# A change to a kernel

A Trainium2 kernel in raw Bass. Each change is traced through the code before it is run; then its result is given, and at the end why.

## The inputs

From the reference program:

~~~python
D_MODEL = 1024
BATCH = 1
SEQ = 512
DEPTH = 1
D_MIX = D_MODEL
D_A = D_MIX // 2
D_B = D_MIX - D_A
HEAD_A = 64
G_A = D_A // HEAD_A
HEAD_B = 64
H_B = D_B // HEAD_B
CHUNK = 128
DECAY_RANK = 64
ICLR_RANK = 64
LN_EPS = 1e-5
GN_EPS = 64e-5
ALPHA = (2 * DEPTH) ** 0.25
BETA = (8 * DEPTH) ** -0.25
N_COLS_A = 3 * D_A
N_COLS_B = 4 * D_B + DECAY_RANK + ICLR_RANK
N_COLS = N_COLS_A + N_COLS_B
DEPTH_2 = 2
CTX_LEN = 256
GRID_W = 64
N_MIXERS = 3
E_BRANCH = 2 * D_MODEL
MLA_HEADS = D_MODEL // 64
MLA_NOPE = 128
MLA_ROPE = 64
MLA_V = 128
MLA_WIDTH = MLA_HEADS * MLA_V
MLA_Q_RANK = D_MODEL // 4
MLA_KV_RANK = D_MODEL // 8
MLA_SPLITS = (MLA_Q_RANK, MLA_Q_RANK + MLA_KV_RANK, MLA_Q_RANK + MLA_KV_RANK + MLA_ROPE)
MLA_IN = MLA_Q_RANK + MLA_KV_RANK + MLA_ROPE + MLA_WIDTH
ROPE_BASE = 10000.0
Q_BLOCK = 128
S5_GROUP = 16
S5_GROUPS = E_BRANCH // S5_GROUP
S5_STATE = 64
S5_CHUNK = 128
DT_MIN = 0.001
DT_MAX = 0.1
CONV_WIDTH = 31
CONV_PAD = CONV_WIDTH // 2
def setup_inputs(seed=0):
    out = dict(first_inputs(seed))
    for name, value in second_inputs(seed + 1).items():
        if name != "x":
            out[name + "_2"] = value
    return out
def setup_inputs(seed=0):
    import zlib
    import numpy as np
    out = dict(_drawn_inputs(seed))
    spreads = {}
    factors = {'b_ada': 3.985,
     'ln_v_g': 8.0,
     'ln_v_b': 8.0,
     'b_spatial': 3.405,
     'w_up': 3.04,
     'k_k': 5.125,
     'k_a': 3.3,
     'gn_g': 7.695,
     'gn_b': 8.0,
     'ln_b': 2.761,
     'c_2': 2.767,
     'ctx_2': 8.0,
     'c_ctx_2': 8.0,
     'b_mod_2': 8.0,
     'mla_w_in_2': 2.946,
     'mla_q_norm_2': 8.0,
     'mla_kv_norm_2': 8.0,
     'mla_w_uq_2': 8.0,
     'mla_w_uk_2': 8.0,
     'mla_w_uv_2': 3.115,
     'mla_w_out_2': 3.155,
     's5_w_in_2': 4.412,
     's5_lam_re_2': 64.0,
     's5_lam_im_2': 64.0,
     's5_log_dt_2': 64.0,
     's5_b_re_2': 64.0,
     's5_b_im_2': 64.0,
     's5_c_re_2': 64.0,
     's5_c_im_2': 64.0,
     's5_d_2': 4.871,
     's5_w_glu_2': 4.421,
     's5_b_glu_2': 51.104,
     's5_w_out_2': 4.358}
    for name, (base, spread) in spreads.items():
        noise = np.random.default_rng([zlib.crc32(name.encode()), seed]).standard_normal(out[name].shape)
        drawn = base * np.exp(spread * noise) if base else spread * noise
        out[name] = __import__('jax').numpy.asarray(drawn.astype(out[name].dtype))
    for name, factor in factors.items():
        out[name] = (out[name] * factor).astype(out[name].dtype)
    return out
~~~

## The kernel

This version passes the check below. Parts that the changes do not touch are left out, as marked.

~~~python
import math
from contextlib import ExitStack
import numpy as np
import concourse.bass as bass
from concourse import mybir
ALU = mybir.AluOpType
ACT = mybir.ActivationFunctionType
AX = mybir.AxisListType
F32 = mybir.dt.float32
F32R = mybir.dt.float32r
P = 128
BANK = 512
D = 1024
KD = D // P
T = 512
CTX = 256
# ... lines 17 to 20 left out
HEAD = 64
NPAIR = D_B // P
CHUNK = 64
NCHUNK = T // CHUNK
W_IN_TILES = 29
IN_ORDER = [*range(4, 8), *range(0, 4), *range(8, W_IN_TILES)]
LEVELS = 5
# ... lines 28 to 34 left out
SOFTMAX_SCALE = (128 + 64) ** -0.5
GROUPS, STATE, GS = 128, 64, 16
PAIRS = GROUPS // 2
STEP = 8
C_LAT, C_CTX = T // STEP, CTX // STEP
C_ALL = C_CTX + C_LAT
SLOT = KD * P
RING = 6
# ... lines 43 to 49 stand in the diff
    ("c_2", KD), ("c_ctx_2", KD), ("b_mod_0", 3 * KD), ("b_mod_1", 3 * KD), ("ln_g_20", KD),
    ("ln_b_20", KD), ("ln_g_21", KD), ("ln_b_21", KD), ("q_norm", 2), ("kv_norm", 1),
# ... lines 52 to 57 left out
def constants():
    r = np.arange(P)
    row, col = r[:, None], r[None, :]
# ... lines 61 to 77 left out
    out["reset"] = np.tile((np.arange(T) % CHUNK != 0).astype(np.float32), (P, 1))
    pos = np.arange(T, dtype=np.float32)
    inv = (np.float32(10000.0) ** (-np.arange(16, dtype=np.float32) / np.float32(16))).astype(np.float32)
    ang_r = np.floor(pos / 64)[:, None] * inv
    ang_c = (pos % 64)[:, None] * inv
# ... lines 83 to 96 stand in the diff
    s += [("mla_in", i, SLOT, ("mla_in", i)) for i in range(4)]
    s += [("mla_in", i, SLOT, ("mla_in", i)) for i in range(4, 20)]
    s += [("mla_head", i, 768, ("head", i)) for i in range(HEADS)]
    s += [("mla_out", i, SLOT, ("mla_out", i)) for i in range(2 * KD)]
# ... lines 101 to 104 left out
class Count:
    def __init__(self, semaphore, table):
        self.semaphore, self.table, self.value = semaphore, table, 0
    def mark(self, *step):
        self.table[step] = (self.semaphore, self.value)
    def up(self, *step):
        self.value += 1
        if step:
            self.mark(*step)
        return self.value
def build(nc, io, known):
    stream = weight_stream()
    slot_of = {key: n for n, (_, _, _, key) in enumerate(stream)}
    memory = ExitStack()
    with memory:
        psum = memory.enter_context(nc.psum_tensor("psum", [P, 8, BANK], F32))
        pe_done = memory.enter_context(nc.semaphore("pe_done"))
        act_done = memory.enter_context(nc.semaphore("act_done"))
        dve_done = memory.enter_context(nc.semaphore("dve_done"))
        pool_done = memory.enter_context(nc.semaphore("pool_done"))
        done = {"pe": pe_done, "act": act_done, "dve": dve_done, "pool": pool_done}
        steps = {}
        pe_count, act_count = Count("pe", steps), Count("act", steps)
        dve_count, pool_count = Count("dve", steps), Count("pool", steps)
        def at(*step):
            who, count = known.get(step, ("pe", 1))
            return done[who], count
        small_loaded = memory.enter_context(nc.semaphore("small_loaded"))
        x_loaded = memory.enter_context(nc.semaphore("x_loaded"))
# ... lines 134 to 136 left out
        slot_loaded = [memory.enter_context(nc.semaphore(f"slot_loaded_{i}")) for i in range(RING)]
        s5_loaded = [memory.enter_context(nc.semaphore(f"s5_loaded_{i}")) for i in range(4)]
        lam_loaded = memory.enter_context(nc.semaphore("lam_loaded"))
        table_loaded = memory.enter_context(nc.semaphore("table_loaded"))
        lags_moved = [memory.enter_context(nc.semaphore(f"lags_moved_{i}")) for i in range(4)]
        def sb(stack, name, shape):
            return stack.enter_context(nc.sbuf_tensor(name, [P] + shape, F32))
        ring = sb(memory, "ring", [RING, SLOT])
        const = sb(memory, "const", [CONST_ROOM])
# ... lines 146 to 156 stand in the diff
                return const[:, n:n + CHUNK]
            n = MASKS.index(name)
# ... lines 159 to 164 stand in the diff
        def slot(key):
            return ring[:, slot_of[key] % RING, :]
        def tile_w(key, k, width=P):
            return slot(key)[:, k * width:(k + 1) * width]
        def need_slot(e, key):
            n = slot_of[key]
            e.wait_ge(slot_loaded[n % RING], 16 * (n // RING + 1))
        def bank(n, a=0, b=BANK):
            return psum[:, n, a:b]
        def flat(a, b):
            return psum[:, :, :].rearrange("p b n -> p (b n)")[:, a:b]
        def over(ap, n):
# ... lines 177 to 208 stand in the diff
                parts = [(flat(5 * BANK - CTX, 5 * BANK), 0, CTX), (flat(5 * BANK, 5 * BANK + T), CTX, T)]
            sums = flat(5 * BANK + T - tokens, 5 * BANK + T)
# ... lines 211 to 215 left out
                            ins = nc.tensor.matmul(o, mask("ones"), src[:, k, a:a + n],
                                                   start=(k == 0), stop=(k == KD - 1))
# ... lines 218 to 255 left out
        def split_weights(name, buffers, keys):
# ... lines 257 to 279 left out
            def pe_part(pe, u, out, values, first, last):
                pe.wait_ge(*at(name, "rest", u))
                for k in range(UNIT_K):
                    ks = slice(k * P, (k + 1) * P)
# ... lines 284 to 300 left out
        def start_dve(dve):
            for i, v in enumerate((LN_EPS, GN_EPS, NORM_EPS, 1e-12)):
                nc.vector.memset(eps[:, i:i + 1], v).then_inc(dve_done, 1)
# ... lines 304 to 351 stand in the diff
        uT = sb(gm, "uT", [4, T])
        gT = sb(gm, "gT", [4, T])
# ... lines 354 to 397 left out
        def project_dve(dve):
# ... lines 399 to 402 left out
            for i in range(17):
# ... lines 404 to 407 left out
                dst = rkvg[:, i, :] if i < 16 else wdad[:, :]
# ... lines 409 to 512 left out
        up = sb(rw, "up", [D_B])
# ... lines 514 to 537 left out
        def half(e):
            return slice(64 * e, 64 * e + 64)
# ... lines 540 to 545 left out
        def rwkv_start_dve(dve):
            nc.vector.tensor_scalar(kscale[:, 0, :], col("k_a"), -1.0, 1.0, ALU.mult, ALU.add).then_inc(dve_done, 1)
# ... lines 548 to 551 left out
        def rwkv_prep_pe(pe, q):
            if q == 0:
                pe.wait_ge(*at("tanh_wd"))
# ... lines 555 to 580 stand in the diff
                ins.then_inc(pe_done, 1)
                pe_count.up("rw", q, "turned", tt)
        def rwkv_prep_act(act, q):
# ... lines 584 to 586 left out
            nc.scalar.activation(a_cm[:, :], bank(0), ACT.Sigmoid, bias=col("w0", q)).then_inc(act_done, 1)
# ... lines 588 to 608 left out
        def rwkv_prep_dve(dve, q):
# ... lines 610 to 624 left out
            dve.wait_ge(dve_done, dve_count.up("rw", q, "G"))
            v.tensor_scalar(k_new[:, :], k_, col("k_k", q), None, ALU.mult).then_inc(dve_done, 1)
# ... lines 627 to 632 stand in the diff
            v.tensor_tensor(kk[:, :], k_new[:, :], tmp[:, :], ALU.mult).then_inc(dve_done, 1)
            dve.wait_ge(dve_done, dve_count.up())
            dve.wait_ge(*at("rw", q, "rate"))
            v.tensor_scalar(k_new[:, :], b_rate[:, :], col("k_a", q), kscale[:, 0, q:q + 1], ALU.mult, ALU.add).then_inc(dve_done, 1)
# ... lines 637 to 654 left out
            v.tensor_tensor(ke_cm[:, :], k_new[:, :], ke_cm[:, :], ALU.mult).then_inc(dve_done, 1)
# ... lines 656 to 662 stand in the diff
        def rwkv_unit_pe(pe, q):
# ... lines 664 to 692 left out
            for level in range(1, LEVELS + 1):
                last = level == LEVELS
# ... lines 695 to 713 left out
            for e in range(2):
                b = 4 * e + 1
                ZT, AKV = unit["ZT", e], unit["AKV", e]
                pe.wait_ge(*at("rw", q, "AKV_copied", e))
                pe.wait_ge(*at("rw", q, ("ZT", LEVELS), e))
                for tt in range(TT):
                    for part in range(2):
                        for odd in range(2):
                            h = half(odd)
                            src = tm[h, tt, 0, half(e)] if part == 0 else AKV[h, tt, :]
# ... lines 724 to 727 left out
            for e in range(2):
# ... lines 729 to 747 left out
                for tt in range(TT):
                    for odd in range(2):
                        rows = half(odd)
                        o = psum[half(e), 4 * odd, tt * HEAD:(tt + 1) * HEAD]
                        mm(o, W[rows, tt, 0:HEAD], tm[rows, tt, 1, half(e)], start=True, stop=True)
                    for part in range(2):
                        for odd in range(2):
                            rows = half(odd)
                            o = psum[half(e), 4 * odd, 256 + tt * HEAD:256 + (tt + 1) * HEAD]
                            lhs, rhs = ((tm[rows, tt, 1, half(e)], W[rows, tt, HEAD:P]),
                                        (tm[rows, tt, 2, half(e)], tm[rows, tt, 3, half(e)]))[part]
                            ins = mm(o, lhs, rhs, start=(part == 0), stop=(part == 1))
# ... lines 760 to 766 stand in the diff
                pe.wait_ge(*at("rw", q, "state_added", c))
                for e in range(2):
                    ins = mm(psum[half(e), 3 + 4 * odd, tt * CHUNK:(tt + 1) * CHUNK], states[half(e), c, :], r_read[half(e), cs],
# ... lines 770 to 773 left out
                if c < NCHUNK - 1:
                    for e in range(2):
                        ins = mm(psum[half(e), 5, c * HEAD:(c + 1) * HEAD], carry[half(e), c, :], states[half(e), c, :],
# ... lines 777 to 784 stand in the diff
                nc.scalar.activation(unit["AT", e][:, :, :], blocks(4 * e + 1), ACT.Copy).then_inc(act_done, 1)
                act.wait_ge(act_done, act_count.up("rw", q, "AT_copied", e))
            for level in range(1, LEVELS + 1):
                for e in range(2):
                    act.wait_ge(*at("rw", q, ("U", level), e))
                    nc.scalar.activation(unit["U", e][:, :, :], blocks(4 * e + 1), ACT.Copy).then_inc(act_done, 1)
                    act.wait_ge(act_done, act_count.up("rw", q, ("U_copied", level), e))
            for e in range(2):
                act.wait_ge(*at("rw", q, "AKV", e))
                nc.scalar.activation(unit["AKV", e][:, :, :], tt4(bank(4 * e, 0, 256)), ACT.Copy).then_inc(act_done, 1)
                act.wait_ge(act_done, act_count.up("rw", q, "AKV_copied", e))
            for e in range(2):
# ... lines 797 to 802 stand in the diff
                act.wait_ge(act_done, act_count.up("rw", q, "y_copied"))
# ... lines 804 to 814 left out
        def rwkv_unit_dve(dve, q):
# ... lines 816 to 863 left out
            for odd in range(2):
                v.tensor_tensor(carry[:, odd:NCHUNK:2, :], blocks(4 * odd), decay_eye[:, odd:NCHUNK:2, :],
                                ALU.add).then_inc(dve_done, 1)
                dve.wait_ge(dve_done, dve_count.up("rw", q, "carry"))
            for odd in range(2):
                v.tensor_copy(inject[:, odd:NCHUNK:2, :], tt4(bank(4 * odd, 256, 512))).then_inc(dve_done, 1)
# ... lines 870 to 872 left out
            for c in range(1, NCHUNK - 1):
                dve.wait_ge(*at("rw", q, "state_mm", c))
# ... lines 875 to 881 stand in the diff
                nc.tensor.matmul(bank(2 * (q % 2)), mask("block_ones"), rkvg[:, q, :], start=True, stop=True).then_inc(pe_done, 1)
                pe_count.up("gn", q, "sum")
                pe.wait_ge(*at("gn", q, "sq"))
                nc.tensor.matmul(bank(2 * (q % 2) + 1), mask("block_ones"), tmp[:, :], start=True, stop=True).then_inc(pe_done, 1)
                pe_count.up("gn", q, "ss")
        def group_norm_act(act):
            for q in range(NPAIR):
                act.wait_ge(*at("gn", q, "ss"))
                nc.scalar.activation(kk[:, :], bank(2 * (q % 2) + 1), ACT.Sqrt, bias=eps[:, 1:2], scale=1.0 / HEAD).then_inc(act_done, 1)
# ... lines 891 to 964 left out
        NPD = 2 * PAIRS
        power = sb(layers, "power", [2, NPD, STEP + 1])
        b_factor = sb(layers, "b_factor", [2, NPD])
        decay8 = sb(layers, "decay8", [NPD])
# ... lines 969 to 1016 left out
                        ins = nc.tensor.matmul(o, mask("ones"), sq3[:, 0, a:a + n], start=True, stop=True)
# ... lines 1018 to 1024 left out
                            ins = nc.tensor.matmul(o, mask("ones"), (sq3[:, 1, a:a + n], h2q[:, a:a + n])[i],
                                                   start=(i == 0), stop=(i == 1))
# ... lines 1027 to 1061 left out
            def tt(o, a, b, op):
                v.tensor_tensor(o, a, b, op).then_inc(dve_done, 1)
                dve.wait_ge(dve_done, dve_count.up())
# ... lines 1065 to 1442 left out
        s5 = ExitStack()
        TILE_PAIRS = PAIRS // KE
        TPD = 2 * TILE_PAIRS
        bc = sb(s5, "bc", [4, TPD, GS])
        b_bar = sb(s5, "b_bar", [2, 2, TPD, GS])
        b_bar_split = sb(s5, "b_bar_split", [2, TPD, 2, GS])
        c_pow = sb(s5, "c_pow", [2, 2, TPD, STEP + 1, GS])
# ... lines 1450 to 1457 stand in the diff
        skip = sb(s5, "skip", [PAIRS])
        eye = sb(s5, "eye", [GS])
        u_tm = ctxT[:, :, :].rearrange("p k t -> p (k t)").rearrange("p (b g s i) -> p b g s i", b=2, s=STEP, i=GS)
        b_bar = const[:, CONST_ROOM - 2 * TPD * GS:CONST_ROOM].rearrange("p (r t i) -> p r t i", r=2, i=GS)
        lags = const[:, 4 * P:4 * P + 2 * 4 * 240].rearrange("p (b g n) -> p b g n", b=2, n=240)
        mod_c, mod_s, zs = (dve_tmp[:, i * 4 * C_ALL:(i + 1) * 4 * C_ALL].rearrange("p (d r c) -> p d r c", d=2, r=2)
                            for i in range(3))
        def s5_start_dve(dve):
            v = nc.vector
            for k in range(KD):
                v.tensor_scalar(h3[:, k, :, 0:C_CTX], ctxT[:, k, :].rearrange("p (c s) -> p s c", s=STEP),
                                mods[1][:, KD + k, 0:1], mods[1][:, k, 0:1], ALU.mult, ALU.add).then_inc(dve_done, 1)
                dve.wait_ge(dve_done, dve_count.up())
# ... lines 1471 to 1476 stand in the diff
            dve.wait_ge(dve_done, dve_count.up())
        def tile_cols(m):
            return slice(m * TPD, (m + 1) * TPD)
        def b_bar_pool(pool, m):
            def tt(o, a, b, op, *key):
                nc.gpsimd.tensor_tensor(o, a, b, op).then_inc(pool_done, 1)
                pool.wait_ge(pool_done, pool_count.up(*key))
# ... lines 1484 to 1494 left out
        def b_pow_pool(pool, m):
            def tt(o, a, b, op, *key):
                nc.gpsimd.tensor_tensor(o, a, b, op).then_inc(pool_done, 1)
                pool.wait_ge(pool_done, pool_count.up(*key))
# ... lines 1499 to 1501 left out
            part = pool_tmp[:, :].rearrange("p (t s i) -> p t s i", t=TILE_PAIRS, s=STEP)
# ... lines 1503 to 1513 left out
        def c_pow_dve(dve, m, i):
# ... lines 1515 to 1522 left out
            part = dve_tmp[:, :].rearrange("p (t s i) -> p t s i", t=TPD, s=n)
# ... lines 1524 to 1580 left out
        def u_act(act, m, hf):
# ... lines 1582 to 1586 left out
            src = psum[0:C_ALL, hf, :].rearrange("p (s g i) -> p g s i", s=4, i=GS)
# ... lines 1588 to 1590 left out
        def b_split_act(act, m):
# ... lines 1592 to 1596 left out
            for e in range(2):
                nc.scalar.activation(b_bar_split[:, :, :, e, :], b_bar, ACT.Copy,
                                     scale=mask("block_ones")[:, 64 * e:64 * e + 1]).then_inc(act_done, 1)
# ... lines 1600 to 1617 left out
        def lags_dve(dve, m):
            if m >= KE:
                return
            rows = slice(0, 2 * GS)
            for hf in range(2):
# ... lines 1623 to 1625 left out
                src = psum[rows, 4, :].rearrange("p (g n) -> p g n", g=2)[:, :, 0:240]
# ... lines 1627 to 1637 left out
        def turn_pe(pe, n):
            m, pair = divmod(n, TILE_PAIRS)
# ... lines 1640 to 1656 left out
            for e in range(2):
                src = u_tm[0:C_ALL, m % 2, 2 * pair + e, :, :].rearrange("p s i -> p (s i)")
# ... lines 1659 to 1661 left out
        def turn_act(act, n):
            if n >= PAIRS:
                return
            act.wait_ge(*at("s5", "b_turned", n))
# ... lines 1666 to 1682 stand in the diff
            pe.wait_ge(*at("s5", "u_t", n))
            if n >= 1:
                pe.wait_ge(*at("s5", "x_read", n - 1))
            for d in range(2):
                for ri in range(2):
# ... lines 1688 to 1694 stand in the diff
            v = nc.vector
            m, pair = divmod(n, TILE_PAIRS)
            def tt(o, a, b, op, *key):
                v.tensor_tensor(o, a, b, op).then_inc(dve_done, 1)
                dve.wait_ge(dve_done, dve_count.up(*key))
            x = bank(6, 0, 4 * C_ALL).rearrange("p (d r c) -> p d r c", d=2, r=2)
# ... lines 1701 to 1725 stand in the diff
            if n >= 1:
                pe.wait_ge(*at("s5", "y_tm", n - 1))
# ... lines 1728 to 1739 stand in the diff
        def y_act(act, n):
            m, pair = divmod(n, TILE_PAIRS)
# ... lines 1742 to 1744 left out
            for e in range(2):
                g = 2 * pair + e
                nc.scalar.activation(y_tm[0:C_LAT, :, g * GS:(g + 1) * GS],
                                     psum[0:C_LAT, 5 + 2 * e, 0:P].rearrange("p (t i) -> p t i", i=GS), ACT.Copy).then_inc(act_done, 1)
# ... lines 1749 to 1783 left out
        def s5_act(act):
            u_act(act, 0, 0)
# ... lines 1786 to 1795 stand in the diff
                        u_act(act, m + 1, 0)
                    if pair == 2:
# ... lines 1798 to 1942 left out
        def output_sync(sp):
            for k in range(KD):
                sp.wait_ge(*at("ln3", "out", k))
                sp.dma_start(io["out"][:, k, :], z3[:, k, :]).then_inc(stored, 16)
            sp.wait_ge(stored, 16 * KD)
# ... lines 1948 to 1963 stand in the diff
                        sp.dma_start(up[64 * e2:64 * e2 + 64, :], io["up"][64 * e2:64 * e2 + 64, :]).then_inc(gmlp_loaded, 16)
                if n == slot_of[("mla_in", 4)]:
                    sp.wait_ge(*at("end", "first_block", "dve"))
                    sp.wait_ge(*at("end", "first_block", "pe"))
                    sp.wait_ge(*at("end", "first_block", "act"))
                    sp.dma_start(ctxT[:, :, :], io["ctxT"]).then_inc(ctx_loaded, 16)
                    sp.dma_start(lam, io["lam"]).then_inc(lam_loaded, 16)
# ... lines 1971 to 1978 left out
                        sp.wait_ge(*at("s5", "b_bar", tile))
                        sp.wait_ge(*at("s5", "c_pow", tile))
                        sp.dma_start(bc[:, :, :, :], io["bc"][tile + 1]).then_inc(table_loaded, 16)
                    sp.wait_ge(*at("s5", "lag", tile))
# ... lines 1983 to 1987 left out
                        sp.wait_ge(*at("s5", "y", TILE_PAIRS * (tile - 1) - 1))
# ... lines 1989 to 2051 left out
        def _(dve):
# ... lines 2053 to 2080 left out
            glu_dve(dve)
            s5_out_dve(dve)
# ... lines 2083 to 2088 stand in the diff
            for q in range(NPAIR):
                rwkv_unit_pool(pool, q)
            phase_end(pool, pool_count, "rwkv")
# ... lines 2092 to 2109 left out
    return np.concatenate([w, b, a, d, c], axis=-1)
# ... lines 2111 to 2127 left out
    o["w_ada"] = tiles(i["w_ada"], KD)
# ... lines 2129 to 2156 left out
OUT_SHAPE = (P, KD, T)
def program(nc, shapes, known):
    io = {name: nc.dram_tensor(f"in_{name}", shape, F32, kind="ExternalInput").ap() for name, shape in shapes.items()}
    io["lags"] = nc.dram_tensor("lags", (2, GS, 8, 240), F32, kind="Internal").ap()
    io["out"] = nc.dram_tensor("outT", OUT_SHAPE, F32, kind="ExternalOutput").ap()
# ... lines 2162 to 2173 left out
~~~

## The check

Each version is built for the chip and then run in the instruction-level simulator with its race detector on. The run must end, and the outputs must be finite and agree with the reference within bounds. A version can fail by a data race, a semaphore race, a deadlock, NaN or inf, wrong values, a read of memory that it has not written, or a refusal by the build. The simulator fills memory that was never written with NaN and refuses most reads of bytes that still belong to an earlier tile. The race detector takes semaphore waits and drains, with what follows from them, as order. Queue order serves between TensorE's matmuls and transposes, except in the row-tile case below; on another engine it does not order a compute instruction's write after an earlier compute instruction's read, whatever the distance. It also counts as data races, when nothing orders them, two engines on one PSUM bank and 32-partition quadrant, reads included; two matmuls from different row tiles of one tiling mode into one bank and quadrant; and two Pool instructions in which different Q7 cores both read or both write the same 16 partitions, the cores being counted from each operand's start partition. A wait on an engine's compute instruction covers its earlier compute instructions. Most reads of SBUF or PSUM bytes last written under another tensor's name are refused, padding included.

## Change 1, to the kernel above

~~~diff
--- before.py
+++ after.py
@@ -43,7 +43,7 @@
 MASKS = ["ident", "ones", "block_ones", "dup"]
 CHUNK_MASKS = ["diag2_lower", "diag2_upper", "incl_upper", "strict_upper",
                "level1", "level2", "level3", "level4", "level5"]
-TABLES = {"reset": T, "rope": T}
+TABLES = {"reset": T, "rope": T, "pick": 8}
 COLUMNS = [
     ("c", KD), ("b_ada", 3 * KD), ("mu_b", 17), ("w0", NPAIR), ("a0", NPAIR), ("k_k", NPAIR),
     ("k_a", NPAIR), ("r_k", NPAIR), ("gn_g", NPAIR), ("gn_b", NPAIR), ("ln_g", KD), ("ln_b", KD),
@@ -83,14 +83,21 @@
     ang = np.concatenate([ang_r, ang_r, ang_c, ang_c], axis=-1).astype(np.float32)
     sign = np.repeat(np.array([-1, 1, -1, 1], np.float32), 16)
     out["rope"] = np.concatenate([np.cos(ang).T, (np.sin(ang) * sign).T]).astype(np.float32)
+    out["pick"] = ((row // 32 == np.arange(8)[None, :] // 2) & (row % 32 == np.arange(8)[None, :] % 2)).astype(np.float32)
     return np.ascontiguousarray(np.concatenate([out[k] for k in MASKS + CHUNK_MASKS + list(TABLES)], axis=1))
 N_MASKS = len(MASKS) * P + len(CHUNK_MASKS) * CHUNK
 N_CONST = N_MASKS + sum(TABLES.values())
 N_LAGS, N_B_BAR = 2 * 8 * 240 // 2, 2 * 8 * GS
 CONST_ROOM = max(N_CONST, len(MASKS) * P + N_LAGS + N_B_BAR)
+FOUR = 4
+VECTOR_BATCHES = [[("ada", i) for i in (2 * n, 2 * n + 1, KD + 2 * n, KD + 2 * n + 1)] for n in range(4)]
+VECTOR_BATCHES += [[("ada", 2 * KD + FOUR * n + j) for j in range(FOUR)] for n in range(2)]
+VECTOR_BATCHES += [[(f"mod{layer}", FOUR * n + j) for j in range(FOUR)] for layer in range(2) for n in range(6)]
+FIRST_GATE, FIRST_MOD = 4, 6
 def weight_stream():
-    s = [("w_ada", i, SLOT, ("ada", i)) for i in range(3 * KD)]
+    s = [("w_ada", i, SLOT, key) for batch in VECTOR_BATCHES[:4] for key in batch for i in (key[1],)]
     s += [("w_in", i, SLOT, ("in", i)) for i in IN_ORDER]
+    s += [("w_ada", i, SLOT, ("ada", i)) for i in range(2 * KD, 3 * KD)]
     s += [("w_mod_0", i, SLOT, ("mod0", i)) for i in range(3 * KD)]
     s += [("w_mod_1", i, SLOT, ("mod1", i)) for i in range(3 * KD)]
     s += [("w_out", i, SLOT, ("out", i)) for i in range(KD)]
@@ -146,11 +153,9 @@
         cols = sb(memory, "cols", [N_COLUMNS])
         xT = sb(memory, "xT", [KD, T])
         eps = sb(memory, "eps", [4])
-        misc = sb(memory, "misc", [18 * KD])
+        misc = sb(memory, "misc", [15 * KD])
         ada = misc[:, 0:3 * KD]
         mods = [misc[:, (3 + 6 * i) * KD:(9 + 6 * i) * KD].rearrange("p (i v) -> p i v", v=2) for i in range(2)]
-        vec2 = misc[:, 15 * KD:17 * KD].rearrange("p (i v) -> p i v", v=2)
-        silu_c = misc[:, 17 * KD:18 * KD].unsqueeze(2)
         def mask(name):
             if name in CHUNK_MASKS:
                 n = len(MASKS) * P + CHUNK_MASKS.index(name) * CHUNK
@@ -159,6 +164,7 @@
             return const[:, n * P:(n + 1) * P]
         reset = const[:, N_MASKS:N_MASKS + T]
         rope = const[:, N_MASKS + T:N_MASKS + 2 * T]
+        pick = const[:, N_MASKS + 2 * T:N_MASKS + 2 * T + 8]
         def col(name, i=None):
             a, n = COLUMN_AT[name]
             return cols[:, a:a + n] if i is None else cols[:, a + i:a + i + 1]
@@ -177,32 +183,38 @@
             return ap.unsqueeze(1).broadcast_to([P, n, ap.shape[-1]])
         def along(ap, n):
             return ap.unsqueeze(2).broadcast_to([P, ap.shape[-1], n])
-        MOD_BATCH = 2 * 3 * KD // (2 * NPAIR)
-        def mod_batch(n):
-            layer, first_tile = divmod(n * MOD_BATCH, 3 * KD)
-            return layer, range(first_tile, first_tile + MOD_BATCH)
-        def mod2_pe(pe, n, bank_no, a, b):
-            layer, batch = mod_batch(n)
-            for j in range(a, b):
-                key = (f"mod{layer}", batch[j])
-                need_slot(pe, key)
-                for k in range(KD):
-                    ins = nc.tensor.matmul(bank(bank_no, 2 * j, 2 * j + 2), tile_w(key, k), vec2[:, k, :],
+        first = ExitStack()
+        vectors = sb(first, "vectors", [2, KD, 32])
+        vec_row = sb(first, "vec_row", [4, P])
+        def rows_pe(pe, n, out, ks=range(KD)):
+            batch = VECTOR_BATCHES[n]
+            if ks[0] == 0:
+                for key in batch:
+                    need_slot(pe, key)
+            for k in ks:
+                for j, key in enumerate(batch):
+                    ins = nc.tensor.matmul(out[32 * j:32 * j + 32, :], vectors[:, min(n // FIRST_MOD, 1), k, :], tile_w(key, k),
                                            start=(k == 0), stop=(k == KD - 1))
+            if ks[-1] == KD - 1:
                 ins.then_inc(pe_done, 1)
-                pe_count.up("free", slot_of[key])
-                pe_count.mark("mod2", n, "turned")
-        def mod2_dve(dve, n, bank_no):
-            layer, batch = mod_batch(n)
-            a, b = batch[0], batch[-1] + 1
-            dve.wait_ge(*at("mod2", n, "turned"))
-            nc.vector.tensor_tensor(mods[layer][:, a:b, :], bank(bank_no, 0, 2 * MOD_BATCH).rearrange("p (i v) -> p i v", v=2),
-                                    along(col(f"b_mod_{layer}")[:, a:b], 2), ALU.add).then_inc(dve_done, 1)
-            dve.wait_ge(dve_done, dve_count.up("mod2", n, "added"))
-            if b == 3 * KD:
-                nc.vector.tensor_scalar(mods[layer][:, KD:2 * KD, :], mods[layer][:, KD:2 * KD, :], 1.0, None,
-                                        ALU.add).then_inc(dve_done, 1)
-                dve.wait_ge(dve_done, dve_count.up("mod2", n, "added"))
+                pe_count.up("vec", n, "rows")
+                for key in batch:
+                    pe_count.mark("free", slot_of[key])
+        def turn_rows_pe(pe, n, row, out):
+            pe.wait_ge(*at("vec", n, "copied"))
+            nc.tensor.matmul(out, vec_row[:, row, :], pick, start=True, stop=True).then_inc(pe_done, 1)
+            pe_count.up("vec", n, "turned")
+        def add_rows_dve(dve, n, src):
+            layer, part = divmod(n - FIRST_MOD, 6)
+            a = FOUR * part
+            dst, bias = mods[layer][:, a:a + FOUR, :], along(col(f"b_mod_{layer}")[:, a:a + FOUR], 2)
+            dve.wait_ge(*at("vec", n, "turned"))
+            src = src.rearrange("p (i v) -> p i v", v=2)
+            if part in (2, 3):
+                nc.vector.scalar_tensor_tensor(out=dst, in0=src, scalar=1.0, in1=bias, op0=ALU.add, op1=ALU.add).then_inc(dve_done, 1)
+            else:
+                nc.vector.tensor_tensor(dst, src, bias, ALU.add).then_inc(dve_done, 1)
+            dve.wait_ge(dve_done, dve_count.up("vec", n, "added"))
         def layer_norm_cm(name, z, tokens, sq, stat, gain, shift, eps_col, outs):
             parts = [(flat(5 * BANK, 5 * BANK + T), 0, T)]
             if tokens > T:
@@ -304,48 +316,51 @@
                 dve.wait_ge(dve_done, dve_count.up())
             dve.wait_ge(small_loaded, 32)
             dve_count.mark("eps")
-        first = ExitStack()
         hT = sb(first, "hT", [KD, T])
-        ada_row = hT[:, 0:6, :].rearrange("p k t -> p (k t)")
+        def vectors_pool(pool):
+            nc.gpsimd.memset(vectors[:, :, :, :], 0.0).then_inc(pool_done, 1)
+            pool_count.up("vectors_zero")
         def ada_act(act):
-            act.wait_ge(small_loaded, 32)
-            nc.scalar.activation(silu_c[:, :, 0], col("c"), ACT.Silu).then_inc(act_done, 1)
-            act.wait_ge(act_done, act_count.up())
-            for i, name in enumerate(("c_ctx_2", "c_2")):
-                nc.scalar.activation(vec2[:, :, i], col(name), ACT.Silu).then_inc(act_done, 1)
-                act.wait_ge(act_done, act_count.up("vectors"))
+            act.wait_ge(small_loaded, 16)
+            act.wait_ge(*at("vectors_zero"))
+            for dst, name in ((vectors[:, 0, :, 0], "c"), (vectors[:, 1, :, 0], "c_ctx_2"), (vectors[:, 1, :, 1], "c_2")):
+                nc.scalar.activation(dst, col(name), ACT.Silu).then_inc(act_done, 1)
+                act_count.up("vectors", name)
         def ada_pe(pe):
-            pe.wait_ge(*at("vectors"))
-            for i in range(3 * KD):
-                need_slot(pe, ("ada", i))
-                for k in range(KD):
-                    ins = nc.tensor.matmul(psum[0:1, i // 4, (i % 4) * P:(i % 4 + 1) * P], silu_c[:, k, :],
-                                           tile_w(("ada", i), k), start=(k == 0), stop=(k == KD - 1))
-                ins.then_inc(pe_done, 1)
-                pe_count.up("free", slot_of[("ada", i)])
-                pe_count.mark("ada", "sum", i)
-            for n in range(6):
-                pe.wait_ge(*at("ada", "row", n))
-                for i in range(4 * n, 4 * n + 4):
-                    ins = nc.tensor.matmul(bank(7, i, i + 1), ada_row[0:1, i * P:(i + 1) * P], mask("ones")[0:1, 0:1],
-                                           start=True, stop=True)
-            ins.then_inc(pe_done, 1)
-            pe_count.up("ada", "turned")
+            pe.wait_ge(*at("vectors", "c"))
+            pe.wait_ge(small_loaded, 32)
+            for n in range(4):
+                rows_pe(pe, n, bank(n, 0, P))
+                turn_rows_pe(pe, n, n, bank(4 + n, 0, 8))
         def ada_dve(dve):
-            for n in range(6):
-                dve.wait_ge(*at("ada", "sum", 4 * n + 3))
-                nc.vector.tensor_copy(ada_row[0:1, n * BANK:(n + 1) * BANK], psum[0:1, n, :]).then_inc(dve_done, 1)
-                dve.wait_ge(dve_done, dve_count.up("ada", "row", n))
-            dve.wait_ge(*at("ada", "turned"))
-            nc.vector.tensor_tensor(ada, bank(7, 0, 3 * KD), col("b_ada"), ALU.add).then_inc(dve_done, 1)
-            dve.wait_ge(dve_done, dve_count.up())
-            nc.vector.tensor_scalar(ada[:, KD:2 * KD], ada[:, KD:2 * KD], 1.0, None, ALU.add).then_inc(dve_done, 1)
-            dve.wait_ge(dve_done, dve_count.up())
-            dve.wait_ge(x_loaded, 16)
-            for k in range(KD):
-                nc.vector.tensor_scalar(hT[:, k, :], xT[:, k, :], ada[:, KD + k:KD + k + 1],
-                                        ada[:, k:k + 1], ALU.mult, ALU.add).then_inc(dve_done, 1)
-                dve.wait_ge(dve_done, dve_count.up("hT", k))
+            for n in range(4):
+                dve.wait_ge(*at("vec", n, "rows"))
+                nc.vector.tensor_copy(vec_row[:, n, :], bank(n, 0, P)).then_inc(dve_done, 1)
+                dve_count.up("vec", n, "copied")
+                shift, scale = (slice(i * KD + 2 * n, i * KD + 2 * n + 2) for i in range(2))
+                dve.wait_ge(*at("vec", n, "turned"))
+                nc.vector.tensor_tensor(ada[:, shift], bank(4 + n, 0, 4)[:, 0:4:2], col("b_ada")[:, shift],
+                                        ALU.add).then_inc(dve_done, 1)
+                dve_count.up()
+                nc.vector.scalar_tensor_tensor(out=ada[:, scale], in0=bank(4 + n, 4, 8)[:, 0:4:2], scalar=1.0,
+                                               in1=col("b_ada")[:, scale], op0=ALU.add, op1=ALU.add).then_inc(dve_done, 1)
+                dve.wait_ge(dve_done, dve_count.up())
+                dve.wait_ge(x_loaded, 16)
+                for k in (2 * n, 2 * n + 1):
+                    nc.vector.tensor_scalar(hT[:, k, :], xT[:, k, :], ada[:, KD + k:KD + k + 1],
+                                            ada[:, k:k + 1], ALU.mult, ALU.add).then_inc(dve_done, 1)
+                    dve_count.up("hT", k)
+        def gate_dve(dve):
+            dve.wait_ge(*at("vec", FIRST_MOD, "turned"))
+            for n in range(2):
+                gate = slice(2 * KD + FOUR * n, 2 * KD + FOUR * n + FOUR)
+                nc.vector.tensor_tensor(ada[:, gate], turned_rows(n)[:, 0:8:2], col("b_ada")[:, gate], ALU.add).then_inc(dve_done, 1)
+                dve.wait_ge(dve_done, dve_count.up("vec", FIRST_GATE + n, "added"))
+        def turned_rows(i):
+            return bank(7, 3 * P + 8 * i, 3 * P + 8 * i + 8)
+        def prep_batches(q):
+            first_mod = FIRST_MOD + 3 * q
+            return (FIRST_GATE, FIRST_GATE + 1, first_mod) if q == 0 else (first_mod,)
         rkvg = sb(first, "rkvg", [16, T])
         wdad = sb(first, "wdad", [T])
         gm = ExitStack()
@@ -555,26 +570,28 @@
                 pe.wait_ge(gmlp_loaded, 16 * 6)
             cs = slice(q * P, (q + 1) * P)
             if q > 0:
-                pe.wait_ge(*at("mod2", 2 * q - 1, "added"))
+                pe.wait_ge(*at("vec", FIRST_MOD + 3 * q - 1, "added"))
                 pe.wait_ge(*at("rw", q - 1, "y_copied"))
                 pe.wait_ge(*at("rw", q - 1, "state_added", NCHUNK - 1))
             nc.tensor.matmul(bank(0), up[0:64, cs], wdad[0:64, :], start=True, stop=True).then_inc(pe_done, 1)
             pe_count.up("rw", q, "w_raw")
             nc.tensor.matmul(bank(1), up[64:128, cs], wdad[64:128, :], start=True, stop=True).then_inc(pe_done, 1)
             pe_count.up("rw", q, "a_raw")
-            mod2_pe(pe, 2 * q, 7, 0, 1)
+            for i, n in enumerate(prep_batches(q)):
+                rows_pe(pe, n, bank(7, i * P, (i + 1) * P))
             pe.wait_ge(*at("rw", q, "k_sq"))
             nc.tensor.matmul(bank(2), mask("block_ones"), tmp[:, :], start=True, stop=True).then_inc(pe_done, 1)
             pe_count.up("rw", q, "k_ss")
-            mod2_pe(pe, 2 * q, 7, 1, MOD_BATCH - 1)
+            for i, n in enumerate(prep_batches(q)):
+                turn_rows_pe(pe, n, i, turned_rows(i))
             pe.wait_ge(*at("rw", q, "rk"))
             nc.tensor.matmul(bank(3), mask("block_ones"), tmp[:, :], start=True, stop=True).then_inc(pe_done, 1)
             pe_count.up("rw", q, "rk_sum")
-            mod2_pe(pe, 2 * q, 7, MOD_BATCH - 1, MOD_BATCH)
             pe.wait_ge(*at("rw", q, "operands"))
             for tt in range(TT):
                 if tt == TT - 1:
-                    pe.wait_ge(*at("mod2", 2 * q, "added"))
+                    for n in prep_batches(q):
+                        pe.wait_ge(*at("vec", n, "added"))
                 ts = slice(tt * P, (tt + 1) * P)
                 for n, src in enumerate((a_cm[:, ts], be_cm[:, ts], ke_cm[:, ts], rkvg[:, 8 + q, ts])):
                     ins = nc.tensor.transpose(bank(4 + tt, n * P, (n + 1) * P), src, mask("ident"))
@@ -627,6 +644,12 @@
             dve.wait_ge(dve_done, dve_count.up())
             v.tensor_tensor(tmp[:, :], k_new[:, :], k_new[:, :], ALU.mult).then_inc(dve_done, 1)
             dve.wait_ge(dve_done, dve_count.up("rw", q, "k_sq"))
+            batches = prep_batches(q)
+            dve.wait_ge(*at("vec", batches[-1], "rows"))
+            v.tensor_copy(vec_row[:, 0:len(batches), :], bank(7, 0, len(batches) * P).rearrange("p (i c) -> p i c", c=P)).then_inc(dve_done, 1)
+            dve_count.up()
+            for n in batches:
+                dve_count.mark("vec", n, "copied")
             dve.wait_ge(*at("rw", q, "k_norm"))
             v.reciprocal(tmp[:, :], kk[:, :]).then_inc(dve_done, 1)
             dve.wait_ge(dve_done, dve_count.up())
@@ -656,7 +679,9 @@
             dve.wait_ge(dve_done, dve_count.up())
             v.tensor_tensor(r_, r_, g_cm[:, :], ALU.mult).then_inc(dve_done, 1)
             dve.wait_ge(dve_done, dve_count.up("rw", q, "operands"))
-            mod2_dve(dve, 2 * q, 7)
+            if q == 0:
+                gate_dve(dve)
+            add_rows_dve(dve, FIRST_MOD + 3 * q, turned_rows(len(prep_batches(q)) - 1))
             dve.wait_ge(*at("rw", q, "rk_sum"))
             v.tensor_tensor(k_, bank(3), v_, ALU.mult).then_inc(dve_done, 1)
             dve.wait_ge(dve_done, dve_count.up("rw", q, "bonus"))
@@ -760,7 +785,8 @@
                 ins.then_inc(pe_done, 1)
                 pe_count.up("rw", q, "chunks", e)
             pe_count.mark("rw", q, "unit_mm")
-            mod2_pe(pe, 2 * q + 1, 1, 0, 1)
+            loop_batches = (FIRST_MOD + 3 * q + 1, FIRST_MOD + 3 * q + 2)
+            rows_pe(pe, loop_batches[0], bank(1, 0, P))
             for c in range(1, NCHUNK):
                 tt, odd = divmod(c, 2)
                 cs = slice(c * CHUNK, (c + 1) * CHUNK)
@@ -777,8 +803,10 @@
                                  start=True, stop=True)
                     ins.then_inc(pe_done, 1)
                     pe_count.up("rw", q, "state_mm", c)
-                if c < MOD_BATCH:
-                    mod2_pe(pe, 2 * q + 1, 1, c, c + 1)
+                if c <= 4:
+                    rows_pe(pe, loop_batches[1], bank(6, 0, P), range(2 * c - 2, 2 * c))
+                if c >= 5 and c < NCHUNK - 1:
+                    turn_rows_pe(pe, loop_batches[c - 5], 3 if c == 5 else 0, bank(1 if c == 5 else 6, P, P + 8))
         def rwkv_unit_act(act, q):
             for e in range(2):
                 act.wait_ge(*at("rw", q, "AT"))
@@ -797,6 +825,11 @@
                 act.wait_ge(*at("rw", q, "W", e))
                 nc.scalar.activation(unit["W", e][:, :, :], tt4(bank(4 * e + 1)), ACT.Copy).then_inc(act_done, 1)
                 act.wait_ge(act_done, act_count.up("rw", q, "W_copied", e))
+            for i in range(2):
+                n = FIRST_MOD + 3 * q + 1 + i
+                act.wait_ge(*at("vec", n, "rows"))
+                nc.scalar.activation(vec_row[:, (3, 0)[i], :], bank((1, 6)[i], 0, P), ACT.Copy).then_inc(act_done, 1)
+                act_count.up("vec", n, "copied")
             act.wait_ge(*at("rw", q, "y"))
             for odd in range(2):
                 nc.scalar.activation(by_parity(rkvg[:, q, :], odd), blocks(3 + 4 * odd), ACT.Copy).then_inc(act_done, 1)
@@ -875,7 +908,8 @@
                 v.tensor_tensor(states[:, c + 1, :], bank(5, c * HEAD, (c + 1) * HEAD), inject[:, c, :],
                                 ALU.add).then_inc(dve_done, 1)
                 dve.wait_ge(dve_done, dve_count.up("rw", q, "state_added", c + 1))
-            mod2_dve(dve, 2 * q + 1, 1)
+            for i in range(2):
+                add_rows_dve(dve, FIRST_MOD + 3 * q + 1 + i, bank((1, 6)[i], P, P + 8))
         def group_norm_pe(pe):
             for q in range(NPAIR):
                 pe.wait_ge(*at("rw", q, "y_copied"))
@@ -1450,8 +1484,9 @@
         b_pow = sb(s5, "b_pow", [2, 2, TPD, STEP, GS])
         pool_tmp = sb(s5, "pool_tmp", [512])
         table = sb(s5, "table", [2, 2, TPD, C_ALL])
+        decay = sb(s5, "decay", [4, C_ALL])
         b_pow_t = sb(s5, "b_pow_t", [2, 4, P])
-        u_t = sb(s5, "u_t", [2, 2, 2, C_ALL])
+        u_t = sb(s5, "u_t", [2, 2, C_CTX + C_ALL])
         x_in = sb(s5, "x_in", [2, 2, 2, C_LAT])
         lag_m = sb(s5, "lag_m", [2, 2 * TILE_PAIRS, P])
         y_tm = sb(s5, "y_tm", [STEP, P])
@@ -1471,6 +1506,8 @@
                 v.tensor_scalar(h3[:, k, :, C_CTX:C_ALL], xT[:, k, :].rearrange("p (c s) -> p s c", s=STEP),
                                 mods[1][:, KD + k, 1:2], mods[1][:, k, 1:2], ALU.mult, ALU.add).then_inc(dve_done, 1)
                 dve.wait_ge(dve_done, dve_count.up("h3", k))
+            v.memset(decay[:, :, 0:1], 0.0).then_inc(dve_done, 1)
+            dve.wait_ge(dve_done, dve_count.up())
             dve.wait_ge(small_loaded, 48)
             v.tensor_tensor(eye[0:2 * GS, :], mask("ident")[0:2 * GS, 0:GS], mask("ident")[0:2 * GS, GS:2 * GS],
                             ALU.add).then_inc(dve_done, 1)
@@ -1666,17 +1703,27 @@
             if n >= 2:
                 act.wait_ge(*at("s5", "x", n - 2))
             nc.scalar.activation(b_pow_t[:, n % 2, :, :], bank(2).rearrange("p (j c) -> p j c", j=4), ACT.Copy).then_inc(act_done, 1)
-            act.wait_ge(act_done, act_count.up("s5", "b_pow_t", n))
+            act_count.up("s5", "b_pow_t", n)
             act.wait_ge(*at("s5", "u_turned", n))
             if n >= 2:
                 act.wait_ge(*at("s5", "y", n - 2))
             src = bank(3, 0, 2 * C_ALL).rearrange("p (e c) -> p e c", e=2)
-            nc.scalar.activation(u_t[:, n % 2, 0, :, :], src, ACT.Copy).then_inc(act_done, 1)
-            act.wait_ge(act_done, act_count.up())
-            nc.scalar.activation(u_t[:, n % 2, 1, :, 0:C_CTX], src[:, :, C_CTX - 1::-1], ACT.Copy).then_inc(act_done, 1)
-            act.wait_ge(act_done, act_count.up())
-            nc.scalar.activation(u_t[:, n % 2, 1, :, C_CTX:C_ALL], src[:, :, C_ALL - 1:C_CTX - 1:-1], ACT.Copy).then_inc(act_done, 1)
-            act.wait_ge(act_done, act_count.up("s5", "u_t", n))
+            nc.scalar.activation(u_t[:, n % 2, :, 0:C_ALL], src, ACT.Copy).then_inc(act_done, 1)
+            act_count.up()
+            nc.scalar.activation(u_t[:, n % 2, :, C_ALL:C_ALL + C_CTX], src[:, :, 0:C_CTX], ACT.Copy).then_inc(act_done, 1)
+            act_count.up("s5", "u_t", n)
+        def decay_act(act, n):
+            if n >= PAIRS:
+                return
+            if n >= 1:
+                act.wait_ge(*at("s5", "scanned", n - 1))
+            for d in range(2):
+                nc.scalar.activation(decay[:, 2 * d:2 * d + 2, 1:C_ALL], over(mask("ones")[:, 1:C_ALL], 2), ACT.Copy,
+                                     scale=decay8[:, 2 * n + d:2 * n + d + 1]).then_inc(act_done, 1)
+                act_count.up("s5", "decay", n)
+        def u_seq(n, d, e):
+            last = C_CTX + C_ALL - 1
+            return u_t[:, n % 2, e, 0:C_ALL] if d == 0 else u_t[:, n % 2, e, last:last - C_ALL:-1]
         def x_pe(pe, n):
             if n >= PAIRS:
                 return
@@ -1688,7 +1735,7 @@
                     j = 2 * d + ri
                     for e in range(2):
                         ins = nc.tensor.matmul(psum[half(e), 6, j * C_ALL:(j + 1) * C_ALL],
-                                               b_pow_t[:, n % 2, j, half(e)], u_t[:, n % 2, d, e, :], start=True, stop=True)
+                                               b_pow_t[:, n % 2, j, half(e)], u_seq(n, d, e), start=True, stop=True)
             ins.then_inc(pe_done, 1)
             pe_count.up("s5", "x", n)
         def state_dve(dve, n):
@@ -1701,25 +1748,30 @@
             both_parts = lambda i, a, b: (table[:, m % 2, i, 2 * pair:2 * pair + 2, a:b].unsqueeze(2)
                                           .broadcast_to([P, 2, 2, b - a]))
             dve.wait_ge(*at("s5", "x", n))
-            tt(mod_c, x, both_parts(0, 0, C_ALL), ALU.mult)
+            v.tensor_tensor(mod_c, x, both_parts(0, 0, C_ALL), ALU.mult).then_inc(dve_done, 1)
+            dve_count.up()
             tt(mod_s, x, both_parts(1, 0, C_ALL), ALU.mult, "s5", "x_read", n)
-            tt(mod_c[:, :, 0, :], mod_c[:, :, 0, :], mod_s[:, :, 1, :], ALU.add)
+            v.tensor_tensor(mod_c[:, :, 0, :], mod_c[:, :, 0, :], mod_s[:, :, 1, :], ALU.add).then_inc(dve_done, 1)
+            dve_count.up()
             tt(mod_c[:, :, 1, :], mod_c[:, :, 1, :], mod_s[:, :, 0, :], ALU.subtract)
-            for d in range(2):
-                decay = decay8[:, 2 * n + d:2 * n + d + 1].broadcast_to([P, C_ALL])
-                for ri in range(2):
-                    v.tensor_tensor_scan(zs[:, d, ri, :], decay, mod_c[:, d, ri, :], 0.0, ALU.mult, ALU.add).then_inc(dve_done, 1)
-                    dve.wait_ge(dve_done, dve_count.up())
+            dve.wait_ge(*at("s5", "decay", n))
+            flat3 = lambda ap: ap.rearrange("p d r c -> p (d r c)")
+            v.tensor_tensor_scan(flat3(zs), decay[:, :, :].rearrange("p j c -> p (j c)"), flat3(mod_c), 0.0,
+                                 ALU.mult, ALU.add).then_inc(dve_done, 1)
+            dve.wait_ge(dve_done, dve_count.up("s5", "scanned", n))
             a, b = C_CTX - 1, C_ALL - 1
-            tt(mod_c[:, :, :, 0:C_LAT], zs[:, :, :, a:b], both_parts(0, a, b), ALU.mult)
+            v.tensor_tensor(mod_c[:, :, :, 0:C_LAT], zs[:, :, :, a:b], both_parts(0, a, b), ALU.mult).then_inc(dve_done, 1)
+            dve_count.up()
             tt(mod_s[:, :, :, 0:C_LAT], zs[:, :, :, a:b], both_parts(1, a, b), ALU.mult)
             if n >= 2:
                 dve.wait_ge(*at("s5", "y", n - 2))
             for d in range(2):
                 for ri, op in enumerate((ALU.subtract, ALU.add)):
                     o = x_in[:, n % 2, d, ri, :]
-                    o = o if d == 0 else o[:, ::-1]
-                    tt(o, mod_c[:, d, ri, 0:C_LAT], mod_s[:, d, 1 - ri, 0:C_LAT], op, "s5", "x_in", n)
+                    v.tensor_tensor(o if d == 0 else o[:, ::-1], mod_c[:, d, ri, 0:C_LAT], mod_s[:, d, 1 - ri, 0:C_LAT],
+                                    op).then_inc(dve_done, 1)
+                    dve_count.up("s5", "x_in", n)
+            dve.wait_ge(*at("s5", "x_in", n))
         def y_pe(pe, n):
             m, pair = divmod(n, TILE_PAIRS)
             pe.wait_ge(*at("s5", "x_in", n))
@@ -1728,12 +1780,13 @@
             if pair == 0:
                 pe.wait_ge(lags_moved[2 + m % 2], 16 * 8 * (m // 2 + 1))
             cp = c_pow[:, m % 2, :, :, :, :]
+            out = [psum[0:C_LAT, 5 + 2 * e, 0:P] for e in range(2)]
             for e in range(2):
-                o = psum[0:C_LAT, 5 + 2 * e, 0:P]
-                nc.tensor.matmul(o, u_t[:, n % 2, 0, e, C_CTX:C_ALL], lag_m[:, m % 2, 2 * pair + e, :], start=True, stop=False)
-                for d, lo in ((0, 1), (1, 0)):
-                    for ri in range(2):
-                        ins = nc.tensor.matmul(o, x_in[half(e), n % 2, d, ri, :], cp[half(e), ri, 2 * pair + d, lo:lo + STEP, :],
+                nc.tensor.matmul(out[e], u_t[:, n % 2, e, C_CTX:C_ALL], lag_m[:, m % 2, 2 * pair + e, :], start=True, stop=False)
+            for d, lo in ((0, 1), (1, 0)):
+                for ri in range(2):
+                    for e in range(2):
+                        ins = nc.tensor.matmul(out[e], x_in[half(e), n % 2, d, ri, :], cp[half(e), ri, 2 * pair + d, lo:lo + STEP, :],
                                                start=False, stop=(d == 1 and ri == 1))
             ins.then_inc(pe_done, 1)
             pe_count.up("s5", "y", n)
@@ -1786,10 +1839,12 @@
             u_act(act, 0, 1)
             b_split_act(act, 0)
             turn_act(act, 0)
+            decay_act(act, 0)
             for m in range(KE):
                 for pair in range(TILE_PAIRS):
                     n = m * TILE_PAIRS + pair
                     turn_act(act, n + 1)
+                    decay_act(act, n + 1)
                     if pair == 0 and m > 0:
                         y_turn_act(act, m - 1)
                     if pair == 1:
@@ -1948,16 +2003,18 @@
         block = memory.enter_context(nc.Block())
         @block.sync
         def _(sp):
-            sp.dma_start(const[:, 0:N_CONST], io["const"]).then_inc(small_loaded, 16)
             sp.dma_start(cols[:, :], io["cols"]).then_inc(small_loaded, 16)
-            sp.dma_start(xT[:, :, :], io["xT"]).then_inc(x_loaded, 16)
             for n, (tensor, i, floats, _) in enumerate(stream):
+                if n == FOUR:
+                    sp.wait_ge(small_loaded, 16)
+                    sp.dma_start(const[:, 0:N_CONST], io["const"]).then_inc(small_loaded, 16)
+                    sp.dma_start(xT[:, :, :], io["xT"]).then_inc(x_loaded, 16)
                 if n == 8:
                     sp.dma_start(lnv[:, :, :], io["lnv"].partition_broadcast(P)).then_inc(gmlp_loaded, 16)
                     sp.dma_start(w_sp[:, :, :], io["w_sp"]).then_inc(gmlp_loaded, 16)
                     for e2 in range(2):
                         sp.dma_start(b_sp[64 * e2:64 * e2 + 64, :, :], io["b_sp"][e2].partition_broadcast(64)).then_inc(gmlp_loaded, 16)
-                if n == slot_of[("mod0", RING - 1)]:
+                if n == slot_of[("ada", 2 * KD + RING - 1)]:
                     for who in ("pe", "act", "dve"):
                         sp.wait_ge(*at("end", "projections", who))
                     for e2 in range(2):
@@ -2083,6 +2140,7 @@
             ln3_dve(dve)
         @block.gpsimd
         def _(pool):
+            vectors_pool(pool)
             project_pool(pool)
             mask_pool(pool)
             phase_end(pool, pool_count, "projections")
~~~

### Trace

1. Hunks in order.
- `TABLES` and `constants`: 8-column `pick` added; 18 `VECTOR_BATCHES`; the stream is reordered.
- `misc` shrinks; `vec2` and `silu_c` go; `pick` is a view of `const`.
- `first` opens earlier with `vectors` and `vec_row`; `rows_pe`, `turn_rows_pe`, `add_rows_dve` replace `mod2_*`.
- Ada: Pool memset, rows in banks 0-3, turns in banks 4-7, `gate_dve`.
- RWKV prep: rows and turns in bank 7, VectorE copy.
- RWKV unit: banks 1 and 6, ScalarE copies to `vec_row` rows 3 and 0.
- S5: `decay`, new `u_t` shape, self-waits dropped, one scan, reversed moving operand, `y_pe` reordered.
- Sync: `cols` first, `const` and `xT` at n = 4, `up` loads moved; `vectors_pool` called.

2. Constants. `N_MASKS` = 512 + 576 = 1088, `pick` lies at 2112:2120, and `CONST_ROOM` = max(2120, 512 + 1920 + 256) = 2688, unchanged. `lags` (512:2432) covers `pick` only in S5, after batch 17. `mask("ones")` at 128:256 survives. SBUF grows by 4096 bytes in `first` and by 1536 − 1024 bytes in `s5`; the total cannot be formed from the printed lines.

3. Values. `pick` column c selects row 32·(c//2) + c%2. Tile j of a batch lands on partitions 32j:32j+32, with vector v at row 32j+v and zeros below from the memset, so all 128 rows are written. For n = 0 the batch is tiles 0, 1, 8, 9: columns 0, 2 give `shift` 0:2 and columns 4, 6 give `scale` 8:10 with the +1. For n = 3: tiles 6, 7, 14, 15. Mod column 2i+v matches `mods[..., v]`, ctx first. Parts 2 and 3 are tiles 8..15, the old `KD:2 * KD`. Output starts 0/32/64/96 are the tile positions allowed by the Trainium skill, "TensorE: Matmul & The Clock Gate".

4. `small_loaded`. Can `const` help to meet ScalarE's wait for 16? `sp.wait_ge(small_loaded, 16)` stands before the `const` DMA, so `cols` alone gives the first 16. TensorE and `start_dve` wait for 32 before `pick` and `b_ada`. The dropped ScalarE wait for 32 matters for `const`, and its printed `const` reads come in S5, behind TensorE waits.

5. Ring. Order: 16 ada, 29 in, 8 gate (slots 45..52), 48 mod. Consumption is batches 4, 5, 6, 7, 8 at q = 0, then 9-11, 12-14, 15-17: stream order. A batch at slots s..s+3 reuses the ring places of s−6..s−3, all from finished work. The projections wait sits at slot 50; slots 45..49 depend only on `in` tiles, so `up` loads before TensorE needs a gate slot freed. No cycle forms.

6. Ada ordering. Silu waits for `vectors_zero`; the three writes touch separate columns. TensorE waits only for `("vectors", "c")`, enough for `vectors[:, 0]`. Is `vectors[:, 1]` ordered before batch 6? For q > 0 `y_copied` is a later ScalarE step. For q = 0 TensorE waits for `tanh_wd`, whose producer is left out; a later ScalarE count covers the earlier Silu writes. Bank n is read after `rows`, bank 4+n after `turned`. `dve.wait_ge(dve_done, dve_count.up())` covers both `ada` writes before `hT` reads them. The wait for `copied` 3 covers VectorE's reads of banks 0-6. Bank 7 is read later, before `hT` 6; the projection's bank choice is left out.

7. Prep, bank 7. At q = 0 the rows fill 0:128, 128:256, 256:384 and the turns 384:408. Does a `start=True` break an open group? Each batch finishes k = 0..7 before the next starts, and within a batch each j has its own quadrant. The Trainium skill, "PSUM — Partial Sum Buffer", says the flag clears bits and keeps data, so finished sums stay readable. The copy waits for the last batch's `rows`; each turn waits for `copied`; `gate_dve` waits for the turn of batch 6, the last. The transposes at tt = 3 wait for `added` of all three. For q > 0 `y_copied` releases bank 7. The write of `vec_row` row 0 follows the c = 6 turn of q−1, covered by the later `rows` count.

8. Unit, banks 1 and 6. Batch 7 goes to bank 1 after `chunks`; its last printed reader before that is the ScalarE `W` copy, and TensorE's wait for `W_copied` is left out, though it reads `W` in `chunks`. Batch 8 runs k = (0,1) at c = 1 up to (6,7) at c = 4. At c = 1 to 4 the loop's other matmuls use banks 3, 7 and 5, so the group in bank 6 stays intact. Its first write follows `state_added` 1, which covers earlier VectorE reads; printed ScalarE reads never name bank 6. Turns at c = 5 and 6 wait for `copied`, which needs only `rows`. `add_rows_dve` waits for `turned`, and the next prep waits for `added` of batch 8 (6 + 3 − 1). For q = 3 the batches are 16 and 17, in range.

9. `turn_act`. With the self-waits gone, `b_pow_t[n % 2]` is held by `x` n−2 and `u_t[n % 2]` by `x` and `y` n−2, which follow the earlier ScalarE writes through `u_t`. The two `u_t` writes are 0:96 and 96:128, disjoint, and `u_t` is marked on the second.

10. `u_seq`. For d = 1 the slice is 127:31:−1: indices 127..96 are ctx 31..0, then 95..32 are the latent part reversed, 96 elements as in the old copies. Is a negative step legal on the moving operand? The TensorE page of the skill mentions negative column steps only for weights; for the moving side the Trainium skill does not say. This stays open.

11. `decay`. Column 0 is zeroed by VectorE with a self-wait; ScalarE writes 1:96, so all 384 elements are written under that name. j = 2d + ri matches `(d r c)`. A zero factor at each segment start gives the segment's first input, as the initial 0.0 did. `decay_act(n+1)` waits for `scanned` n, and the scan waits for `decay`, marked at d = 1. `scanned` n needs `x` n and `decay` n, both fed by earlier ScalarE steps; the TensorE and VectorE loop orders are left out, as is the writer of `decay8`.

12. `state_dve` pairs without a wait. First pair: writes `mod_c`, then `mod_s`, neither reads the other. Second: parts 0 and 1 of `mod_c`, reading only `mod_s`. Third follows the `scanned` wait. The four `x_in` writes are disjoint, and `dve.wait_ge(*at("s5", "x_in", n))` orders their reads before the next trip's overwrite.

13. `y_pe`. Row halves now alternate, yet e = 0 writes bank 5 alone and e = 1 bank 7 alone, each opened by its own `start=True`. No bank sees two 64-row tiles.

14. Weighing. No printed line gives a certain fault. Possible ones, by when met: a build refusal over the reversed moving operand or the 4 KiB of SBUF; then a bank 7 conflict at the start of the projections; then an S5 cycle through unseen loop orders. The riskiest printed access is the group held open in bank 6 and its ScalarE read, closed by `act.wait_ge(*at("vec", n, "rows"))` and `pe.wait_ge(*at("vec", n, "copied"))`. The version is expected to pass.

Verdict before the run: it passes the check (chance of passing: 66 in 100).

### Result

The version passed the check. It also gave the right result on a Trainium2 chip.

## Why change 1 passed

A near version failed with a data race:

~~~text
PsumBankConflict: PSUM bank conflict (core 0): PE WRITE(psum) and the earlier DVE READ(psum) both use PSUM bank 7, partitions 0-31, and nothing orders them: the earlier instruction is DVE instruction #97 and engine PE is only synchronized with DVE instructions through #89.
Prior Instruction I-18186 : DVE TensorCopy wait:S[pe_done]>=69 out=[dt.float32@vec_row_set:[[512, 128], [1, 128]]] in=[dt.float32@psum_set+3584:[[4096, 128], [1, 128]]]  update:S[dve_done]++1
[cut]
~~~

From that version to this one (the hunks that bear on the fault; 5 others are left out):

~~~diff
--- before.py
+++ after.py
@@ -645,8 +645,10 @@
             v.tensor_tensor(tmp[:, :], k_new[:, :], k_new[:, :], ALU.mult).then_inc(dve_done, 1)
             dve.wait_ge(dve_done, dve_count.up("rw", q, "k_sq"))
-            for i, n in enumerate(prep_batches(q)):
-                dve.wait_ge(*at("vec", n, "rows"))
-                v.tensor_copy(vec_row[:, i, :], bank(7, i * P, (i + 1) * P)).then_inc(dve_done, 1)
-                dve_count.up("vec", n, "copied")
+            batches = prep_batches(q)
+            dve.wait_ge(*at("vec", batches[-1], "rows"))
+            v.tensor_copy(vec_row[:, 0:len(batches), :], bank(7, 0, len(batches) * P).rearrange("p (i c) -> p i c", c=P)).then_inc(dve_done, 1)
+            dve_count.up()
+            for n in batches:
+                dve_count.mark("vec", n, "copied")
             dve.wait_ge(*at("rw", q, "k_norm"))
             v.reciprocal(tmp[:, :], kk[:, :]).then_inc(dve_done, 1)
~~~

The tightest place is bank 7 in the RWKV prep at q = 0. `rows_pe` writes batches 4, 5 and 6 into columns 0:128, 128:256 and 256:384 back to back, each over all four quadrants, with no VectorE wait between them.

The deciding rule is that two engines may not use one bank and quadrant unordered, even on disjoint columns. The message states it by bank and partitions, and the Trainium skill, "PSUM — Partial Sum Buffer", states the same and reports error 1004 on trn2.

The near version copied each batch after its own `rows` mark. The named `TensorCopy` reads `psum_set+3584`, which is 7 × 512, so bank 7, columns 0:128, into row 0 of `vec_row`. That fits the copy of batch 4. The TensorE write is cut from the message; it is likely the j = 0 matmul of batch 5, partitions 0-31, issued before TensorE's wait for `k_sq`.

This version waits with `dve.wait_ge(*at("vec", batches[-1], "rows"))` and copies once, so all three batches have finished. Every batch's `copied` mark points at that one copy, and `turn_rows_pe` waits for it before TensorE writes 384:408 of the same bank.

The trace in hindsight. The forecast was right. Step 7 decided it: "The copy waits for the last batch's `rows`". Step 14 ranked bank 6 riskiest; the near run failed in bank 7.

Step 8, "printed ScalarE reads never name bank 6": the new copy reads `bank((1, 6)[i], 0, P)`, ordered by `rows`, `copied` and `y_copied`. Step 12, "reading only `mod_s`": each also reads its own part of `mod_c` in place; the parts are disjoint.

Steps 6 (`tanh_wd`, projection banks), 8 (`W_copied`) and 11 (loop orders, `decay8`) rested on left-out lines. The pass settles those, the space and the build's acceptance of the reversed moving operand; the chip run gave right values with it.

To carry over. When several matmul results are packed into disjoint columns of one PSUM bank, check that the reading engine waits for the last TensorE write queued into that bank and quadrant, not only for the result it copies, and that TensorE's next write there waits for the read.
